# Encoder with relative-bias attention, depthwise convolution and routed expert feed-forward layers

A Trainium2 kernel in raw Bass, and a series of changes to it. Each change is traced through the code, then its result is given.

The kernel runs one instruction stream per engine, and explicit semaphores order the streams. Attention walks over head pairs with two alternating slots for weights, keys and values: TensorE forms scores and transposes into PSUM banks, ScalarE takes exponentials, VectorE normalises, and SP and Pool move data by DMA. The convolution walks over channel chunks, with ScalarE filling `cvec[s]` and the state columns of `u[s]` and VectorE applying the gate and the taps. In the expert layers Pool scatters token rows into `x_sorted`, pairs of experts run in double-buffered turns, overflow blocks run in extra turns on slot 0, and Pool gathers the results from `y_sorted`. Counters such as `u_filled`, `zeros_in`, `y_out` and `extra_end` carry the order between engines and DMAs.

## The inputs

The reference program's inputs, by name, type and shape:

~~~text
x_prompt: float32 [1, 512, 1024]
x_sample: float32 [1, 64, 1024]
cache_attn_k: float32 [1, 1, 128, 16, 64]
cache_attn_v: float32 [1, 1, 128, 16, 64]
cache_conv: float32 [1, 1, 30, 1024]
norm_mix: float32 [2, 1024]
norm_ffn: float32 [2, 1024]
norm_final: float32 [1024]
w_qkv: float32 [1, 1024, 3072]
w_o: float32 [1, 1024, 1024]
rel_table: float32 [1, 16, 257]
w_pw1: float32 [1, 1024, 2048]
b_pw1: float32 [1, 2048]
w_dw: float32 [1, 31, 1024]
b_dw: float32 [1, 1024]
ln_g: float32 [1, 1024]
ln_b: float32 [1, 1024]
w_pw2: float32 [1, 1024, 1024]
b_pw2: float32 [1, 1024]
w_group: float32 [2, 1024, 4]
b_group: float32 [2, 4]
w_router: float32 [2, 1024, 32]
b_router: float32 [2, 32]
w_gate: float32 [2, 32, 1024, 256]
w_up: float32 [2, 32, 1024, 256]
w_down: float32 [2, 32, 256, 1024]
~~~

## The kernel

This version passes the check below. Parts that the changes do not touch are left out, as marked.

~~~python
from contextlib import ExitStack
import concourse.bass as bass
from concourse import mybir
F32 = mybir.dt.float32
I32 = mybir.dt.int32
ALU = mybir.AluOpType
ACT = mybir.ActivationFunctionType
AX = mybir.AxisListType
P = 128
TAPS_HALF = 64
BIG = 3.0e38
class Steps:
    def __init__(self, engine, sem):
        self.engine, self.sem, self.base, self.count = engine, sem, 0, 0
    def done(self, instruction):
        instruction.then_inc(self.sem, 1)
        self.count += 1
        self.engine.wait_ge(self.sem, self.base + self.count)
    def enter(self, turn, per_turn):
        self.base, self.start = turn * per_turn + self.count, self.count
        self.count = 0
    def leave(self, turns, per_turn):
        assert self.count == per_turn, self.count
        self.base, self.count = 0, self.start + turns * per_turn
def encoder(nc, x_prompt, x_sample, cache_attn_k, cache_attn_v, cache_conv,
# ... lines 26 to 29 left out
    SEQ, D = x_prompt.shape[1:]
    DEC = x_sample.shape[1]
    TOKENS = SEQ + DEC
    TILES = SEQ // P + 1
    rows = [P] * (TILES - 1) + [DEC]
    C = D // P
    KEEP, HEADS, HD = cache_attn_k.shape[2:]
    PAIRS = HEADS // 2
    NREL = rel_rev.shape[2]
    CHUNK = TAPS_HALF
    TAPS = w_dw.shape[1]
    STATE = TAPS - 1
    GROUPS = w_group.shape[2]
    EXPERTS = w_router.shape[2]
    PER_GROUP = EXPERTS // GROUPS
    FE = w_gate.shape[3]
    FC = FE // P
    LAYERS = w_gate.shape[0]
    HALF = D // 2
    CAP = P // 2
    EPAIRS = EXPERTS // 2
    MAXQ = (TOKENS - 1) // CAP
    OVER = 2 * ((2 * TOKENS // CAP + 1) // 2)
    OPAIRS = OVER // 2
    RC = GROUPS + EXPERTS
    assert HD == CHUNK == DEC and HEADS * HD == D and KEEP == P and C == 8 and FC == 2
    SCALE = float(HD) ** -0.5
    KCOLS = SEQ + KEEP + DEC
    WIN = 2 * P
    EXT = P - 1 + WIN
    SPAN = STATE + SEQ + STATE + DEC
    OUTS = SPAN - STATE
    UNITS = 2 * TILES
    with ExitStack() as ctx:
        def sb(name, shape, dt=F32):
            return ctx.enter_context(nc.sbuf_tensor(name, shape, dt))
        def sem(name):
            return ctx.enter_context(nc.semaphore(name))
        bank = [ctx.enter_context(nc.psum_tensor(f"bank{i}", [P, 512], F32)) for i in range(8)]
        bias_rows = nc.dram_tensor("bias_rows", [P, HEADS, EXT], F32).ap()
        SLOTS = (EXPERTS + OVER) * CAP
        x_sorted = nc.dram_tensor("x_sorted", [SLOTS, D], F32).ap()
        y_sorted = nc.dram_tensor("y_sorted", [SLOTS, D], F32).ap()
# ... lines 73 to 110 left out
        def cut(flat, sizes):
            out, at = [], 0
            for n in sizes:
                out.append(flat[:, at:at + n])
                at += n
            assert at <= flat.shape[1], (at, flat.shape)
            return out
# ... lines 118 to 149 left out
        NV = TAPS + 5
# ... lines 151 to 180 left out
            def __init__(self, tag, slots=2):
                two = lambda n: [sem(f"{tag}_{n}{s}") for s in range(slots)]
                self.x_in, self.gu_in, self.dn_in, self.y_out = two("x_in"), two("gu_in"), two("dn_in"), two("y_out")
                (self.xt_mm, self.xt_ev_a, self.xt_ev_d, self.gu_mm, self.silu, self.hid, self.ht_mm, self.ht_ev,
                 self.dn_mm, self.y_ev_a, self.y_ev_d) = (
                    sem(f"{tag}_{n}") for n in ("xt_mm", "xt_ev_a", "xt_ev_d", "gu_mm", "silu", "hid", "ht_mm", "ht_ev",
                                                "dn_mm", "y_ev_a", "y_ev_d"))
# ... lines 188 to 222 left out
        def turn_pe(pe, n):
            for j in range(TILES):
# ... lines 225 to 234 left out
                mm.then_inc(turned, 1)
        def turn_copy(eng, copy, n, j, half, done):
            r, at = rows[j], TILES * n + j
            eng.wait_ge(turned, at + 1)
            src = bank[2 * (at % 2) + half][:].rearrange("p (c t) -> p c t", c=4)
            copy(xt[:, 4 * half:4 * half + 4, j * P:j * P + r], src[:, :, 0:r]).then_inc(done, 1)
        def turn_act(act, n):
            for j in range(TILES):
                turn_copy(act, nc.scalar.copy, n, j, 0, turn_ev_a)
        def turn_dve(dve, n):
            for j in range(TILES):
                turn_copy(dve, nc.vector.tensor_copy, n, j, 1, turn_ev_d)
        def wait_x(eng, n, j):
            if n == 0:
                eng.wait_ge(x_in, 32)
            elif n % 2:
                eng.wait_ge(proj_ev, 2 * TILES * (n // 2) + 2 * (j + 1))
            else:
                eng.wait_ge(combined, TILES * (n // 2 - 1) + j + 1)
        GAINS = {0: 1, 1: 2, 2: 3, 3: 5, 4: 6}
        B_PW2_LOAD = 4
        def broadcast(row):
            return bass.AP(row.tensor, row.offset, [[0, P], [1, row.shape[-1]]])
        def xt_tile(c, j):
            return xt[:, c, j * P:j * P + rows[j]]
# ... lines 260 to 280 left out
        def unit(uu):
            h, i = uu % 2, uu // 2 - 1
            if i < 0:
                return h, None, DEC, KEEP + DEC
            return h, i, P, (i + 1) * P
        PT_LEAD = 5
        SC_LEAD = 2
        def attn_pe(pe):
            def project(n, s, k, step):
# ... lines 290 to 300 left out
                if step == 2:
                    pe.wait_ge(os_ev, n)
                    pe.wait_ge(krow_ev, n)
                    for w in range(2):
                        for c in range(C):
                            nc.tensor.matmul(bank[2][:, w * DEC:(w + 1) * DEC], wa[s][:, w, c, :], xt[:, c, SEQ:TOKENS],
                                             start=c == 0, stop=c == C - 1)
                    nc.tensor.transpose(bank[2][:, P:2 * P], kcache[:, s, :], ident[:, :]).then_inc(small_mm, 1)
                if step == 3:
                    pe.wait_ge(q_ev, n + 1)
# ... lines 311 to 321 left out
            def scores(n, s, uu):
                h, i, q, nk = unit(uu)
                g = n * UNITS + uu
                if uu == 0:
                    pe.wait_ge(q_ev, n + 1)
                    pe.wait_ge(k_ev, n + 1)
                    pe.wait_ge(small_ev, n + 1)
                pe.wait_ge(score_free, g - 1 + SC_LEAD)
                q0 = SEQ if i is None else i * P
                k0 = SEQ if i is None else 0
                nc.tensor.matmul(bank[3 + uu % 2][0:q, 0:nk], qz[s][:, h, q0:q0 + q], kt[s][:, k0:k0 + nk],
                                 start=True, stop=True).then_inc(score_mm, 1)
            def turn(n, s, uu):
                h, i, q, nk = unit(uu)
                g = n * UNITS + uu
                pe.wait_ge(probs, g + 1)
                pe.wait_ge(pt_ev, g - 1 + PT_LEAD)
                b = bank[5 + uu % 2]
                for j in range((nk + P - 1) // P):
                    m = min(P, nk - j * P)
                    if i is None and j == 0:
                        nc.tensor.matmul(b[0:m, 0:q], prob[0:q, uu % 5, 0:m], ident[0:q, 0:q], start=True, stop=True)
                        continue
                    mm = nc.tensor.transpose(b[0:m, j * q:(j + 1) * q], prob[0:q, uu % 5, j * P:j * P + m], ident[0:q, 0:q])
                mm.then_inc(pt_mm, 1)
            def values(n, s, k, uu):
                h, i, q, nk = unit(uu)
                g = n * UNITS + uu
                pe.wait_ge(pt_ev, g + 1 + PT_LEAD)
                if uu == 0:
                    pe.wait_ge(v_ev, n + 1)
                    pe.wait_ge(v4_ev, n + 1)
                    pe.wait_ge(vc_in[s], 16 * (k + 1))
                hd = slice(h * HD, (h + 1) * HD)
                if i is None:
                    nc.tensor.matmul(bank[2][hd, 0:DEC], vv[s][:, TILES, hd], pt[:, uu % 2, 0:DEC], start=True, stop=False)
                    mm = nc.tensor.matmul(bank[2][hd, 0:DEC], vv[s][0:DEC, TILES - 1, hd], pt[0:DEC, uu % 2, DEC:2 * DEC],
                                          start=False, stop=True)
                    if uu == 1:
                        mm.then_inc(os_mm, 1)
                    return
                if uu == 2:
                    pe.wait_ge(op_ev, n)
                for j in range(i + 1):
                    mm = nc.tensor.matmul(bank[7][hd, i * P:(i + 1) * P], vv[s][:, j, hd], pt[:, uu % 2, j * P:(j + 1) * P],
                                          start=j == 0, stop=j == i)
                if uu == UNITS - 1:
                    mm.then_inc(op_mm, 1)
            def key_rows(n, s):
                pe.wait_ge(os_ev, n + 1)
                nc.tensor.transpose(bank[2][:, 0:P], kt[s][:, SEQ - KEEP:SEQ], ident[:, :])
                nc.tensor.transpose(bank[2][0:DEC, P:2 * P], kt[s][:, SEQ + KEEP:KCOLS], ident[:, :]).then_inc(krow_mm, 1)
            def pair(n, s, k, more):
                s2, k2 = (s + 1) % 2, k + (s + 1) // 2
# ... lines 376 to 379 left out
                for uu in range(UNITS):
# ... lines 381 to 383 left out
                    if uu >= 1:
                        values(n, s, k, uu - 1)
                    if uu == 2 and more:
                        project(n + 1, s2, k2, 1)
                    if uu == 4:
                        key_rows(n, s)
                    if uu == 6 and more:
                        project(n + 1, s2, k2, 2)
                    if uu == 7 and more:
                        project(n + 1, s2, k2, 3)
                    if uu == 9 and more:
                        project(n + 1, s2, k2, 4)
                values(n, s, k, UNITS - 1)
# ... lines 397 to 401 left out
            with pe.Fori(0, PAIRS // 2 - 1) as it:
                for s in range(2):
                    pair(2 * it + s, s, it, True)
            for s in range(2):
                pair(PAIRS - 2 + s, s, PAIRS // 2 - 1, s == 0)
        def attn_act(act, steps):
            def query_copy(n, s):
                act.wait_ge(q_mm, n + 1)
                for h in range(2):
                    hd = slice(h * HD, (h + 1) * HD)
                    ins = nc.scalar.activation(qz[s][hd, h, 0:SEQ], bank[0][hd, :], ACT.Copy, scale=SCALE)
                ins.then_inc(q_ev, 1)
            def small_copy(n, s):
                act.wait_ge(small_mm, n + 1)
                for h in range(2):
                    hd = slice(h * HD, (h + 1) * HD)
                    nc.scalar.activation(qz[s][hd, h, SEQ:TOKENS], bank[2][hd, 0:DEC], ACT.Copy, scale=SCALE)
                nc.scalar.copy(kt[s][:, SEQ + KEEP:KCOLS], bank[2][:, DEC:2 * DEC])
                nc.scalar.copy(kt[s][:, SEQ:SEQ + KEEP], bank[2][:, P:2 * P]).then_inc(small_ev, 1)
            def key_row_copy(n, s, k):
                act.wait_ge(krow_mm, n + 1)
                act.wait_ge(kv_out[s], 64 * k)
                nc.scalar.copy(k_rows[:, s, 0, :], bank[2][:, 0:P])
                nc.scalar.copy(k_rows[0:DEC, s, 1, :], bank[2][0:DEC, P:2 * P]).then_inc(krow_ev, 1)
            def exps(n, uu):
                h, i, q, nk = unit(uu)
                act.wait_ge(maxed, n * UNITS + uu + 1)
                b = uu % 5
                nc.scalar.activation(prob[0:q, b, 0:nk], prob[0:q, b, 0:nk], ACT.Exp, bias=soft[0:q, 0, b:b + 1],
                                     accum_out=soft[0:q, 1, b:b + 1]).then_inc(exped, 1)
# ... lines 432 to 463 left out
        def attn_dve(dve, steps):
            def key_copy(n, s):
                dve.wait_ge(k_mm, n + 1)
                nc.vector.tensor_copy(kt[s][:, 0:SEQ], bank[1][:]).then_inc(k_ev, 1)
            def value_copy(n, s, k):
                dve.wait_ge(v_mm, n + 1)
                dve.wait_ge(kv_out[s], 64 * k)
                nc.vector.tensor_copy(vv[s][:, 0:TILES - 1, :], bank[0][:].rearrange("p (j n) -> p j n", n=P)).then_inc(v_ev, 1)
            def value4_copy(n, s, k):
                dve.wait_ge(v4_mm, n + 1)
                dve.wait_ge(kv_out[s], 64 * k)
                nc.vector.tensor_copy(vv[s][0:DEC, TILES - 1, :], bank[1][0:DEC, 0:P]).then_inc(v4_ev, 1)
            def add_bias(n, uu):
# ... lines 477 to 492 left out
                nc.vector.tensor_reduce(soft[0:q, 0, b:b + 1], prob[0:q, b, 0:nk], AX.X, ALU.max,
                                        negate=True).then_inc(maxed, 1)
            def normalise(n, uu):
                h, i, q, nk = unit(uu)
                b = uu % 5
                dve.wait_ge(exped, n * UNITS + uu + 1)
                steps.done(nc.vector.reciprocal(soft[0:q, 2, b:b + 1], soft[0:q, 1, b:b + 1]))
                nc.vector.tensor_scalar(prob[0:q, b, 0:nk], prob[0:q, b, 0:nk], soft[0:q, 2, b:b + 1], None,
                                        ALU.mult).then_inc(probs, 1)
            def sample_copy(n):
                dve.wait_ge(os_mm, n + 1)
                nc.vector.tensor_copy(xn_flat[:, dyn(n * TOKENS + SEQ, DEC)], bank[2][:, 0:DEC]).then_inc(os_ev, 1)
            def prompt_copy(n):
                dve.wait_ge(op_mm, n + 1)
                nc.vector.tensor_copy(xn_flat[:, dyn(n * TOKENS, SEQ)], bank[7][:]).then_inc(op_ev, 1)
            def pair(n, s, k, more):
# ... lines 509 to 511 left out
                for uu in range(UNITS):
# ... lines 513 to 515 left out
                    if uu == 3:
                        sample_copy(n)
                        if more:
                            key_copy(n + 1, s2)
                    if uu == 9 and more:
                        value_copy(n + 1, s2, k2)
                        value4_copy(n + 1, s2, k2)
# ... lines 523 to 530 left out
            PER = 2 * UNITS
            with dve.Fori(0, PAIRS // 2 - 1) as it:
                steps.enter(it, PER)
                for s in range(2):
                    pair(2 * it + s, s, it, True)
            steps.leave(PAIRS // 2 - 1, PER)
            for s in range(2):
                pair(PAIRS - 2 + s, s, PAIRS // 2 - 1, s == 0)
        def cols(n):
            return dyn(n * P, P)
        def heads2d(a):
            return a.rearrange("t h d -> t (h d)")
        def attn_sync(sp):
            wq = w_qkv[0].rearrange("(p c) n -> p c n", c=C)
            def load(n, s):
                for w in range(3):
                    sp.dma_start(wa[s][:, w, :, :], wq[:, :, dyn(w * D + n * P, P)]).then_inc(wa_in[s], 16)
                sp.dma_start(kcache[:, s, :], heads2d(cache_attn_k[0, 0])[:, cols(n)]).then_inc(wa_in[s], 16)
            def load_v(n, s):
                sp.dma_start(vv[s][:, TILES, :], heads2d(cache_attn_v[0, 0])[:, cols(n)]).then_inc(vc_in[s], 16)
            for s in range(2):
                load(s, s)
                load_v(s, s)
            sp.dma_start(rel_sb[0:HEADS, P - 1:P - 1 + WIN], rel_rev[0, :, 0:WIN]).then_inc(rel_in, 16)
            sp.wait_ge(rel_ext, 1)
            sp.dma_start(bias_rows.rearrange("r h m -> h r m"),
                         rel_sb[0:HEADS, 0:EXT].unsqueeze(1).to_broadcast([HEADS, P, EXT])).then_inc(rel_out, 16)
            sp.wait_ge(rel_out, 16)
            sp.dma_start(bias, bass.AP(bias_rows.tensor, P - 1, [[HEADS * EXT - 1, P], [EXT, HEADS], [1, WIN]])).then_inc(bias_in, 16)
            sp.dma_start(wo_sb, w_o[0].rearrange("(c p) n -> p c n", p=P)).then_inc(wo_in, 16)
            with sp.Fori(0, PAIRS // 2 - 1) as it:
                for s in range(2):
                    n = 2 * it + s
                    sp.wait_ge(v4_mm, n + 1)
                    load(n + 2, s)
                    sp.wait_ge(os_mm, n + 1)
                    load_v(n + 2, s)
        def attn_pool(pool):
            def store(n, s):
                pool.wait_ge(krow_ev, n + 1)
                pool.wait_ge(v_ev, n + 1)
                pool.wait_ge(v4_ev, n + 1)
                for src, dst in ((k_rows[:, s, 0, :], kp_out[0, 0]), (vv[s][:, TILES - 2, :], vp_out[0, 0])):
                    pool.dma_start(heads2d(dst)[:, cols(n)], src).then_inc(kv_out[s], 16)
                for src, dst in ((k_rows[0:DEC, s, 1, :], ks_out[0, 0]), (vv[s][0:DEC, TILES - 1, :], vs_out[0, 0])):
                    pool.dma_start(heads2d(dst)[KEEP - DEC:KEEP, cols(n)], src).then_inc(kv_out[s], 16)
            with pool.Fori(0, PAIRS // 2) as it:
                for s in range(2):
                    store(2 * it + s, s)
        def router_pe(pe, l):
            pe.wait_ge(turn_ev_a, TILES * (2 * l + 2))
            pe.wait_ge(turn_ev_d, TILES * (2 * l + 2))
# ... lines 583 to 589 left out
            nc.tensor.matmul(bank[5][:, 0:TILES * EXPERTS], lower[:], picked[:].rearrange("p j e -> p (j e)"),
                             start=True, stop=False)
            for back in range(1, TILES):
                nc.tensor.matmul(bank[5][:, back * EXPERTS:TILES * EXPERTS], ones[:],
# ... lines 594 to 598 left out
        def router_act(act, l):
            act.wait_ge(gates_max, l + 1)
            nc.scalar.activation(gsc[:, 1, :, :], gsc[:, 1, :, :], ACT.Exp).then_inc(gates_exp, 1)
            act.wait_ge(second, l + 1)
            nc.scalar.activation(tok[:, 4, :], tok[:, 4, :], ACT.Exp).then_inc(second_exp, 1)
        def router_dve(dve, steps, l):
            V, do = nc.vector, steps.done
            def wide(a, n):
                return a.unsqueeze(2).to_broadcast([P, TILES, n])
            def over_tiles(a):
                return a.unsqueeze(1).to_broadcast([P, TILES, a.shape[1]])
            def first_of(out, values, top, n, tmp):
                do(V.tensor_tensor(out, values, wide(top, n), ALU.is_equal))
                do(V.tensor_tensor(out, out, over_tiles(down_iota[:, 0:n]), ALU.mult))
                do(V.tensor_reduce(tmp, out, AX.X, ALU.max))
                do(V.tensor_tensor(out, out, wide(tmp, n), ALU.is_equal))
# ... lines 615 to 629 left out
            first_of(hot[:, 0, :, :], esc[:, 0, :, :], tok[:, 2, :], EXPERTS, tok[:, 1, :])
            do(V.tensor_scalar(esc[:, 1, :, :], hot[:, 0, :, :], -BIG, None, ALU.mult))
            do(V.tensor_tensor(esc[:, 1, :, :], esc[:, 1, :, :], esc[:, 0, :, :], ALU.add))
            do(V.tensor_reduce(tok[:, 3, :], esc[:, 1, :, :], AX.X, ALU.max))
# ... lines 634 to 639 left out
            dve.wait_ge(second_exp, l + 1)
            do(V.tensor_scalar(tok[:, 6, :], tok[:, 4, :], 1.0, None, ALU.add))
            do(V.tensor_tensor(tok[:, 6, :], tok[:, 6, :], tok[:, 5, :], ALU.mult))
            do(V.reciprocal(gate_w[:, 0, :], tok[:, 6, :]))
# ... lines 644 to 647 left out
            for q in range(MAXQ):
                do(V.tensor_scalar(ecnt[:, 2, :], ecnt[:, 0, :], float(CAP * (q + 1)), None, ALU.is_gt))
                do(V.tensor_tensor(ecnt[:, 1, :], ecnt[:, 1, :], ecnt[:, 2, :], ALU.add))
            do(V.memset(ecnt[:, 3, :], 0.0))
# ... lines 652 to 655 left out
            do(V.tensor_reduce(oexp[:], ocmp[:], AX.X, ALU.add))
            do(V.tensor_scalar(over_expert[:], oexp[:], float(EXPERTS - 1), None, ALU.min))
            do(V.tensor_copy(over_count[:], ecnt[:, 4, EXPERTS - 1:EXPERTS]))
            for k in range(2):
# ... lines 660 to 665 left out
                for q in range(MAXQ):
                    do(V.tensor_scalar(tok[:, 11, :], tok[:, 7, :], float(CAP * (q + 1)), None, ALU.is_ge))
                    do(V.tensor_tensor(tok[:, 10, :], tok[:, 10, :], tok[:, 11, :], ALU.add))
                do(V.tensor_tensor(tok[:, 12, :], tok[:, 9, :], tok[:, 8, :], ALU.subtract))
                do(V.tensor_tensor(tok[:, 12, :], tok[:, 12, :], tok[:, 10, :], ALU.add))
                do(V.tensor_scalar(tok[:, 12, :], tok[:, 12, :], float(EXPERTS - 1), None, ALU.add))
                do(V.tensor_scalar(tok[:, 13, :], tok[:, 10, :], 0.0, None, ALU.is_gt))
                do(V.tensor_tensor(tok[:, 12, :], tok[:, 12, :], tok[:, 13, :], ALU.mult))
                do(V.tensor_tensor(tok[:, 12, :], tok[:, 12, :], tok[:, 8, :], ALU.add))
                do(V.tensor_tensor(tok[:, 12, :], tok[:, 12, :], tok[:, 10, :], ALU.subtract))
                do(V.scalar_tensor_tensor(tok[:, 14, :], tok[:, 12, :], float(CAP), tok[:, 7, :], ALU.mult, ALU.add))
                V.tensor_copy(slot[:, k, :], tok[:, 14, :]).then_inc(routed, 1)
        def scatter_pool(pool, l):
            pool.wait_ge(routed, 2 * (l + 1))
            pool.wait_ge(normed, TILES * (2 * l + 2))
            if l == 0:
                pool.wait_ge(zeros_in, 32)
            for j in range(TILES):
                for k in range(2):
                    pool.indirect_dma_start(x_sorted, bass.IndirectOffsetOnAxis(slot[0:rows[j], k, j:j + 1], 0),
                                            xn[0:rows[j], j, :], None, bounds_check=SLOTS - 1,
                                            oob_is_err=True).then_inc(scattered, 16)
        def gather_pool(pool, l):
            for s in range(2):
                pool.wait_ge(base.y_out[s], 16 * (EPAIRS // 2) * (l + 1))
            pool.wait_ge(extra_end, l + 1)
            pool.wait_ge(scattered, 16 * 2 * TILES * (l + 1))
            for j in range(TILES):
                for k in range(2):
                    dst = (xn, yg)[k]
                    pool.indirect_dma_start(dst[0:rows[j], j, :], None, y_sorted,
                                            bass.IndirectOffsetOnAxis(slot[0:rows[j], k, j:j + 1], 0),
                                            bounds_check=SLOTS - 1, oob_is_err=True).then_inc(gathered[j], 16)
        def combine_dve(dve, steps, l):
            for j in range(TILES):
# ... lines 701 to 706 left out
        def ex_turn_pe(pe, m, i, s, k):
            pe.wait_ge(m.x_in[s], 16 * (k + 1))
            pe.wait_ge(m.xt_ev_a, i)
            pe.wait_ge(m.xt_ev_d, i)
            for c in range(C):
                mm = nc.tensor.transpose(bank[c // 4][:, (c % 4) * P:(c % 4 + 1) * P], xe[s][:, c * P:(c + 1) * P], ident[:])
            mm.then_inc(m.xt_mm, 1)
        def ex_up_pe(pe, m, i, s, k, loads):
# ... lines 715 to 723 left out
        def ex_down_pe(pe, m, i, s, k, loads):
            pe.wait_ge(m.hid, i + 1)
            for c in range(FC):
                mm = nc.tensor.transpose(bank[4][:, c * P:(c + 1) * P], hid[:, c * P:(c + 1) * P], ident[:])
            mm.then_inc(m.ht_mm, 1)
            pe.wait_ge(m.ht_ev, i + 1)
# ... lines 730 to 738 left out
            mm.then_inc(m.dn_mm, 1)
        def ex_turn_copy(eng, copy, m, i, s, half, done):
            eng.wait_ge(m.xt_mm, i + 1)
            copy(xte[s][:, 4 * half:4 * half + 4, :], bank[half][:].rearrange("p (c r) -> p c r", c=4)).then_inc(done, 1)
        def ex_silu_act(act, m, i, s):
            act.wait_ge(m.gu_mm, i + 1)
            act.wait_ge(m.hid, i)
            nc.scalar.activation(sg, bank[2 + s][:, 0:FE], ACT.Silu).then_inc(m.silu, 1)
        def ex_hid_dve(dve, m, i, s):
            dve.wait_ge(m.silu, i + 1)
            nc.vector.tensor_tensor(hid_cp, sg.rearrange("p (q c) -> p q c", c=FC),
                                    bank[2 + s][:, FE:2 * FE].rearrange("p (q c) -> p q c", c=FC), ALU.mult).then_inc(m.hid, 1)
        def ex_ht_dve(dve, m, i):
            dve.wait_ge(m.ht_mm, i + 1)
            nc.vector.tensor_copy(hts, bank[4][:, 0:FE].rearrange("p (c r) -> p c r", c=FC)).then_inc(m.ht_ev, 1)
        def ex_y_copy(eng, copy, m, i, s, k, half, done):
            eng.wait_ge(m.dn_mm, i + 1)
            eng.wait_ge(m.y_out[s], 16 * k)
            copy(ysb[s][:, half * HALF:(half + 1) * HALF], bank[5 + half][:]).then_inc(done, 1)
        def rows_of(a, i):
            return a[dyn(i * P, P), :]
        def turns(eng, body, l, steps=None):
            first = EPAIRS * l
            with eng.Fori(0, EPAIRS // 2 - 1) as it:
                for s in range(2):
                    body(first + 2 * it + s, s, first // 2 + it, 2 * it + s, True)
            for s in range(2):
                body(first + EPAIRS - 2 + s, s, (first + EPAIRS) // 2 - 1, EPAIRS - 2 + s, s == 0)
        def extra_turns(eng, l, body, end=None):
            count = eng.value_load(over_count[0:1, 0:1], min_val=0, max_val=OVER)
            with eng.If(count > 0):
                with eng.Fori(0, OPAIRS) as it:
                    body(it)
                if end is not None:
                    end()
        def experts_pe(pe, l):
            ex_turn_pe(pe, base, EPAIRS * l, 0, EPAIRS // 2 * l)
            def body(i, s, k, local, more):
                ex_up_pe(pe, base, i, s, k, 2)
                if more:
                    ex_turn_pe(pe, base, i + 1, (s + 1) % 2, k + (s + 1) // 2)
                ex_down_pe(pe, base, i, s, k, 1)
            turns(pe, body, l)
            extra = extras[l]
            def further(i):
                ex_turn_pe(pe, extra, i, 0, i)
                ex_up_pe(pe, extra, i, 0, i, 4)
                ex_down_pe(pe, extra, i, 0, i, 2)
            extra_turns(pe, l, further)
        def experts_act(act, l):
            ex_turn_copy(act, nc.scalar.copy, base, EPAIRS * l, 0, 0, base.xt_ev_a)
            def body(i, s, k, local, more):
                ex_silu_act(act, base, i, s)
                if more:
                    ex_turn_copy(act, nc.scalar.copy, base, i + 1, (s + 1) % 2, 0, base.xt_ev_a)
                ex_y_copy(act, nc.scalar.copy, base, i, s, k, 0, base.y_ev_a)
            turns(act, body, l)
            extra = extras[l]
            def further(i):
                ex_turn_copy(act, nc.scalar.copy, extra, i, 0, 0, extra.xt_ev_a)
                ex_silu_act(act, extra, i, 0)
                ex_y_copy(act, nc.scalar.copy, extra, i, 0, i, 0, extra.y_ev_a)
            extra_turns(act, l, further)
        def experts_dve(dve, l):
            ex_turn_copy(dve, nc.vector.tensor_copy, base, EPAIRS * l, 0, 1, base.xt_ev_d)
            def body(i, s, k, local, more):
                ex_hid_dve(dve, base, i, s)
                if more:
                    ex_turn_copy(dve, nc.vector.tensor_copy, base, i + 1, (s + 1) % 2, 1, base.xt_ev_d)
                ex_ht_dve(dve, base, i)
                ex_y_copy(dve, nc.vector.tensor_copy, base, i, s, k, 1, base.y_ev_d)
            turns(dve, body, l)
            extra = extras[l]
            def further(i):
                ex_turn_copy(dve, nc.vector.tensor_copy, extra, i, 0, 1, extra.xt_ev_d)
                ex_hid_dve(dve, extra, i, 0)
                ex_ht_dve(dve, extra, i)
                ex_y_copy(dve, nc.vector.tensor_copy, extra, i, 0, i, 1, extra.y_ev_d)
            extra_turns(dve, l, further)
        def gu_load(sp, l, p, s):
            for w, src in enumerate((w_gate, w_up)):
                sp.dma_start(wgu[s][:, w, :, :, :].rearrange("p e c f -> p e (c f)"),
                             src[l, dyn(2 * p, 2)].rearrange("e (p c) f -> p e (c f)", c=C)).then_inc(base.gu_in[s], 16)
        def dn_load(sp, l, p, s):
            sp.dma_start(wdn[s].rearrange("p e c n -> p e (c n)"),
                         w_down[l, dyn(2 * p, 2)].rearrange("e (p c) n -> p e (c n)", c=FC)).then_inc(base.dn_in[s], 16)
        def first_loads(sp, l, s):
            if s == 0 and l == 0:
                sp.wait_ge(op_ev, PAIRS)
                for b in range(2):
                    sp.wait_ge(kv_out[b], 64 * PAIRS // 2)
            if s == 1:
                sp.wait_ge(proj_ev, 2 * TILES * (l + 1))
            gu_load(sp, l, s, s)
            dn_load(sp, l, s, s)
        def experts_sync(sp, l):
            sp.wait_ge(scattered, 16 * 2 * TILES * (l + 1))
            for s in range(2):
                sp.dma_start(xe[s], rows_of(x_sorted, s)).then_inc(base.x_in[s], 16)
            def body(i, s, k, local, more):
                if local is not None and not isinstance(local, int):
                    sp.wait_ge(base.xt_mm, i + 1)
                    sp.dma_start(xe[s], rows_of(x_sorted, local + 2)).then_inc(base.x_in[s], 16)
                    sp.wait_ge(base.gu_mm, i + 1)
                    gu_load(sp, l, local + 2, s)
                    sp.wait_ge(base.dn_mm, i + 1)
                    dn_load(sp, l, local + 2, s)
                sp.wait_ge(base.y_ev_a, i + 1)
                sp.wait_ge(base.y_ev_d, i + 1)
                sp.dma_start(rows_of(y_sorted, local), ysb[s]).then_inc(base.y_out[s], 16)
            turns(sp, body, l)
            for s in range(2):
                sp.wait_ge(base.y_out[s], 16 * (EPAIRS // 2) * (l + 1))
            extra = extras[l]
            def further(o):
                sp.wait_ge(extra.y_out[0], 16 * o)
                sp.dma_start(xe[0], rows_of(x_sorted, EPAIRS + o)).then_inc(extra.x_in[0], 16)
                for e in range(2):
                    expert = sp.value_load(over_expert[0:1, dyn(2 * o + e, 1)], min_val=0, max_val=EXPERTS - 1)
                    for w, src in enumerate((w_gate, w_up)):
                        sp.dma_start(wgu[0][:, w, e, :, :].rearrange("p c f -> p (c f)"),
                                     src[l, dyn(expert, 1)].rearrange("e (p c) f -> p (e c f)", c=C)).then_inc(extra.gu_in[0], 16)
                    sp.dma_start(wdn[0][:, e, :, :].rearrange("p c n -> p (c n)"),
                                 w_down[l, dyn(expert, 1)].rearrange("e (p c) n -> p (e c n)", c=FC)).then_inc(extra.dn_in[0], 16)
                sp.wait_ge(extra.y_ev_a, o + 1)
                sp.wait_ge(extra.y_ev_d, o + 1)
                sp.dma_start(rows_of(y_sorted, EPAIRS + o), ysb[0]).then_inc(extra.y_out[0], 16)
            def end():
                sp.wait_ge(extras[l].y_out[0], 16 * OPAIRS)
            extra_turns(sp, l, further, end)
            sp.sem_inc(extra_end, 1)
        def conv_sync(sp):
            wp1 = w_pw1[0].rearrange("(p c) n -> p c n", c=C)
            def load(cc, s):
                for w in range(2):
                    sp.dma_start(wp[s][:, w, :, :], wp1[:, :, dyn(w * D + cc * P, P)]).then_inc(wp_in[s], 16)
            for s in range(2):
                load(s, s)
            sp.dma_start(w2, w_pw2[0].rearrange("(c p) n -> p c n", p=P)).then_inc(w2_in, 16)
            sp.dma_start(raw[0:TAPS, :], w_dw[0]).then_inc(raw_in, 16)
            for n, row in enumerate((b_dw[0], ln_g[0], ln_b[0], b_pw1[0, 0:D], b_pw1[0, D:2 * D])):
                sp.dma_start(raw[TAPS + n:TAPS + n + 1, :], row.rearrange("(a n) -> a n", a=1)).then_inc(raw_in, 16)
            first_loads(sp, 1, 0)
            with sp.Fori(0, C // 2 - 1) as it:
                for s in range(2):
                    sp.wait_ge(glu_mm, 2 * it + s + 1)
                    load(2 * it + s + 2, s)
        def conv_small_pe(pe):
            pe.wait_ge(raw_in, 16 * 6)
            for c in range(C):
                mm = nc.tensor.transpose(bank[5][:, c * NV:(c + 1) * NV], raw[0:NV, c * P:(c + 1) * P], ident[0:NV, 0:NV])
            mm.then_inc(raw_mm, 1)
            pe.wait_ge(x_in, 48)
            for c in range(C):
                mm = nc.tensor.transpose(bank[6][:, c * STATE:(c + 1) * STATE], conv_cache[0:STATE, c * P:(c + 1) * P],
                                         ident[0:STATE, 0:STATE])
            mm.then_inc(raw_mm, 1)
        def conv_pe(pe):
# ... lines 897 to 899 left out
            def chunk(n, s, k):
                pe.wait_ge(wp_in[s], 32 * (k + 1))
                pe.wait_ge(glu_done, n)
                for w in range(2):
                    for c in range(C):
                        nc.tensor.matmul(bank[w][:], wp[s][:, w, c, :], xt[:, c, 0:SEQ], start=c == 0, stop=c == C - 1)
                for w in range(2):
                    for c in range(C):
                        mm = nc.tensor.matmul(bank[2][:, w * DEC:(w + 1) * DEC], wp[s][:, w, c, :], xt[:, c, SEQ:TOKENS],
                                              start=c == 0, stop=c == C - 1)
                mm.then_inc(glu_mm, 1)
# ... lines 911 to 914 left out
            for c in range(C):
                mm = nc.tensor.transpose(bank[c // 4][0:2 * STATE, (c % 4) * P:(c % 4 + 1) * P], last_u[:, c, :], ident[:])
            mm.then_inc(last_mm, 1)
            pe.wait_ge(conv_done, C + CONV_LEAD)
# ... lines 919 to 931 left out
            pe.wait_ge(w2_in, 16)
            project_pe(pe, 1, dw, w2)
        def conv_act(act, steps):
            act.wait_ge(raw_mm, 1)
            nc.scalar.copy(chan, bank[5][:, 0:C * NV].rearrange("p (c v) -> p c v", c=C)).then_inc(raw_ev, 1)
            act.wait_ge(raw_mm, 2)
            nc.scalar.copy(state, bank[6][:, 0:C * STATE].rearrange("p (c k) -> p c k", c=C)).then_inc(raw_ev, 1)
            act.wait_ge(raw_ev, 2)
            def fill(n, s):
                act.wait_ge(conv_done, n - 1 + CONV_LEAD)
                nc.scalar.copy(cvec[s], chan_flat[:, dyn(n * NV, NV)])
                nc.scalar.copy(u[s][:, STATE + SEQ:2 * STATE + SEQ],
                               state_flat[:, dyn(n * STATE, STATE)]).then_inc(u_filled, 1)
            def chunk(n, s):
                fill(n, s)
                act.wait_ge(u_filled, n + 1)
                act.wait_ge(glu_mm, n + 1)
                act.wait_ge(glu_done, n)
                g = cvec[s][:, TAPS + 4:TAPS + 5]
                nc.scalar.activation(sig[:, 0:SEQ], bank[1][:], ACT.Sigmoid, bias=g)
                nc.scalar.activation(sig[:, SEQ:TOKENS], bank[2][:, DEC:2 * DEC], ACT.Sigmoid, bias=g).then_inc(sig_done, 1)
                act.wait_ge(glu_done, n + 1)
                nc.scalar.copy(last_flat[:, dyn(2 * n * STATE, STATE)], u[s][:, SEQ:SEQ + STATE])
                nc.scalar.copy(last_flat[:, dyn((2 * n + 1) * STATE, STATE)], u[s][:, SPAN - STATE:SPAN]).then_inc(last_done, 1)
            with act.Fori(0, C // 2) as it:
                for s in range(2):
                    chunk(2 * it + s, s)
            act.wait_ge(last_mm, 1)
            for h in range(2):
                ins = nc.scalar.copy(last_rows[0:2 * STATE, h * HALF:(h + 1) * HALF], bank[h][0:2 * STATE, :])
            ins.then_inc(last_ev, 1)
# ... lines 963 to 970 left out
        CONV_LEAD = 2
        conv_cache = sb("conv_cache", [STATE, D])
        last_rows = raw
        def conv_dve(dve, steps):
            V = nc.vector
# ... lines 976 to 978 left out
            def chunk(n, s):
                a = cvec[s][:, TAPS + 3:TAPS + 4]
                dve.wait_ge(u_filled, n + 1)
                dve.wait_ge(sig_done, n + 1)
                dve.wait_ge(last_done, n)
                V.scalar_tensor_tensor(u[s][:, STATE:STATE + SEQ], bank[0][:], a, sig[:, 0:SEQ], ALU.add, ALU.mult)
                V.scalar_tensor_tensor(u[s][:, SPAN - DEC:SPAN], bank[2][:, 0:DEC], a, sig[:, SEQ:TOKENS],
                                       ALU.add, ALU.mult).then_inc(glu_done, 1)
                dve.wait_ge(glu_done, n + 1)
                w = lambda t: cvec[s][:, t:t + 1]
                steps.done(V.tensor_scalar(acc[s], u[s][:, 0:OUTS], w(0), cvec[s][:, TAPS:TAPS + 1], ALU.mult, ALU.add))
                for t in range(1, TAPS - 1):
                    steps.done(V.scalar_tensor_tensor(acc[s], u[s][:, t:t + OUTS], w(t), acc[s], ALU.mult, ALU.add))
                t = TAPS - 1
                V.scalar_tensor_tensor(xn_flat[:, dyn(n * TOKENS, SEQ)], u[s][:, t:t + SEQ], w(t),
                                       acc[s][:, 0:SEQ], ALU.mult, ALU.add)
                V.scalar_tensor_tensor(xn_flat[:, dyn(n * TOKENS + SEQ, DEC)], u[s][:, SPAN - DEC:SPAN], w(t),
                                       acc[s][:, OUTS - DEC:OUTS], ALU.mult, ALU.add).then_inc(conv_done, 1)
            dve.wait_ge(raw_ev, 2)
            PER = 2 * (TAPS - 1)
# ... lines 999 to 1008 left out
            V.tensor_scalar(sig[:, 0:SEQ], bank[5][:], 1e-5, None, ALU.add)
            V.tensor_scalar(sig[:, SEQ:TOKENS], bank[6][:, 0:DEC], 1e-5, None, ALU.add).then_inc(var_ev, 1)
            dve.wait_ge(std_done, 1)
            steps.done(V.reciprocal(sig[:], sig[:]))
# ... lines 1013 to 1015 left out
        CONSTS = 5
        block = ctx.enter_context(nc.Block())
        @block.sync
        def _(sp):
            xp = x_prompt[0].rearrange("(j p) d -> p j d", p=P)
            sp.dma_start(x[:, 0:TILES - 1, :], xp).then_inc(x_in, 16)
            sp.dma_start(x[0:DEC, TILES - 1, :], x_sample[0]).then_inc(x_in, 16)
            sp.dma_start(gain[:, 0, :], broadcast(norm_mix[0])).then_inc(gain_in, 16)
            attn_sync(sp)
            sp.dma_start(conv_cache[:], cache_conv[0, 0]).then_inc(x_in, 16)
            for l in range(LAYERS):
                sp.wait_ge(normed, TILES * (2 * l + 1))
# ... lines 1028 to 1052 left out
        def _(pool):
            steps = Steps(pool, pool_steps)
            for t, fill, cmp, pat, mult, b in ((ident, 1.0, ALU.not_equal, [[-1, P]], 1, 0),):
                steps.done(pool.memset(t[:], 0.0))
                pool.affine_select(out=t[:], in_=t[:], compare_op=cmp, fill=fill, base=b, pattern=pat,
                                   channel_multiplier=mult).then_inc(ident0, 1)
            steps.done(pool.memset(ones[:], 1.0))
            steps.done(pool.affine_select(out=lower[:], in_=ones[:], compare_op=ALU.is_gt, fill=0.0, base=0,
# ... lines 1061 to 1076 left out
            pool.dma_start(x_sorted.rearrange("(a p) d -> p a d", p=P),
                           gain[:, 1, :].unsqueeze(1).to_broadcast([P, SLOTS // P, D])).then_inc(zeros_in, 16)
            pool.dma_start(y_sorted[EXPERTS * CAP:SLOTS, :].rearrange("(a p) d -> p a d", p=P),
                           gain[:, 1, :].unsqueeze(1).to_broadcast([P, OPAIRS, D])).then_inc(zeros_in, 16)
            attn_pool(pool)
            for l in range(LAYERS):
# ... lines 1083 to 1102 left out
        def _(dve):
            steps = Steps(dve, dve_steps)
            dve.wait_ge(rel_in, 16)
            V = nc.vector
# ... lines 1107 to 1124 left out
        def _(pe):
            pe.wait_ge(ident0, 1)
            turn_pe(pe, 0)
            attn_pe(pe)
# ... lines 1129 to 1139 left out
_INS = ['x_prompt', 'x_sample', 'cache_attn_k', 'cache_attn_v', 'cache_conv', 'norm_mix', 'norm_ffn', 'norm_final',
        'w_qkv', 'w_o', 'rel_table', 'w_pw1', 'b_pw1', 'w_dw', 'b_dw', 'ln_g', 'ln_b', 'w_pw2', 'b_pw2',
        'w_group', 'b_group', 'w_router', 'b_router', 'w_gate', 'w_up', 'w_down']
def kernel(**inputs):
# ... lines 1144 to 1153 left out
    for name in _INS:
# ... lines 1155 to 1159 left out
        args.append(nc.dram_tensor(f"in_{name}", a.shape, mybir.dt.from_np(a.dtype), kind="ExternalInput").ap())
    for i, shape in enumerate(outs):
        args.append(nc.dram_tensor(f"out_{i}", shape, F32, kind="ExternalOutput").ap())
# ... lines 1163 to 1166 left out
~~~

## The check

Each version is built for the chip and then run in the instruction-level simulator with its race detector on. The run must end, and the outputs must be finite and agree with the reference within bounds. A version can fail by a data race (a PSUM bank conflict among them), a semaphore race, a deadlock, NaN or inf, wrong values, a read of memory that it has not written, or a refusal by the build. The simulator fills memory that was never written with NaN and refuses most reads of bytes that still belong to an earlier tile.

## Change 1, to the kernel above

~~~diff
--- before.py
+++ after.py
@@ -339,9 +339,6 @@
                 b = bank[5 + uu % 2]
                 for j in range((nk + P - 1) // P):
                     m = min(P, nk - j * P)
-                    if i is None and j == 0:
-                        nc.tensor.matmul(b[0:m, 0:q], prob[0:q, uu % 5, 0:m], ident[0:q, 0:q], start=True, stop=True)
-                        continue
                     mm = nc.tensor.transpose(b[0:m, j * q:(j + 1) * q], prob[0:q, uu % 5, j * P:j * P + m], ident[0:q, 0:q])
                 mm.then_inc(pt_mm, 1)
             def values(n, s, k, uu):
~~~

The change drops the special case in `turn` that moved the first block of the sample units with a `matmul` against `ident`, so every block now goes through `nc.tensor.transpose`. Two things are to be checked: whether the transpose for `j == 0` writes the same values to the same columns of `b`, and whether `pt_mm` still signals that every block of the unit is in the bank.

For a sample unit, `unit` returns `None` for `i`, with `q` = `DEC` = 64 and `nk` = `KEEP + DEC` = 192, so the loop runs twice. At `j == 0`, `m` is 128 and the transpose writes `b[0:128, 0:64]` from `prob[0:64, uu % 5, 0:128]`, the same slices that the dropped line named. The Trainium skill's page "TensorE: Matmul & The Clock Gate" gives a transpose as a matmul in transpose mode, `in.T @ identity`, and the dropped `matmul` formed `prob.T @ ident`. The values and columns are therefore equal. The prompt units already open the same banks with this call at `j == 0`, and the block at `j == 1` takes columns 64 to 127, so the two blocks do not meet.

After the loop `mm` is the transpose at `j == 1`, as it was with the special case, and it carries `mm.then_inc(pt_mm, 1)`. Matmuls complete in program order on TensorE, so this increment follows the block at `j == 0`. Each sample unit still gives one increment, raised with both blocks in the bank.

Verdict: it passes the check.

Result: the version passed the check.

## Change 2, to the kernel above

~~~diff
--- before.py
+++ after.py
@@ -944,7 +944,6 @@
                                state_flat[:, dyn(n * STATE, STATE)]).then_inc(u_filled, 1)
             def chunk(n, s):
                 fill(n, s)
-                act.wait_ge(u_filled, n + 1)
                 act.wait_ge(glu_mm, n + 1)
                 act.wait_ge(glu_done, n)
                 g = cvec[s][:, TAPS + 4:TAPS + 5]
~~~

The change removes the ScalarE wait on `u_filled` that stood between `fill` and the rest of `chunk` in `conv_act`. Two things are to be checked: whether the copy into `cvec[s]` has completed before the `Sigmoid` activations read `g` as their bias, and whether the vector engine's reads of `u[s]` and `cvec[s]` are still ordered after `fill`.

`fill(n, s)` issues two ScalarE copies. The first writes the `NV` = `TAPS + 5` columns of `cvec[s]`; the second writes into `u[s]` and carries `.then_inc(u_filled, 1)`. The `Sigmoid` activations then read `g = cvec[s][:, TAPS + 4:TAPS + 5]`, the last of those columns. Two waits remain between them. `glu_mm` at `n + 1` counts TensorE's products. `glu_done` at `n` counts chunks up to `n - 1`, whose VectorE code waited for `u_filled` at `n`: that covers fills 0 to `n - 1` and not fill `n`. In chunk 0 the threshold is 0.

Sharing an engine does not close the gap. The Trainium skill's page "VectorE: DVE Perf Modes" reports a same-engine read after write without a semaphore as unsafe, including a ScalarE accumulator output taken as the next operation's `scale`.

On VectorE, `dve.wait_ge(u_filled, n + 1)` still stands ahead of the reads of `u[s]` and `cvec[s]`, so that place holds. The bias read of `cvec[s]` on ScalarE is unordered behind the copy that writes it, which is a data race.

Verdict: it fails with a data race.

Result: the version failed with a data race.

~~~text
RaceCondition: Single-core race (core 0)
READ(ring) without proper synchronization with prior op WRITE(ring) which is Activation instruction #326, but this READ is only synchronized with Activation instructions through #325.
Prior Instruction I-1230 : ACT TensorCopy out=[dt.float32@ring_set+21008:[[24576, 128], [1, 36]]] in=[dt.float32@ring_set:R[Activation_tmp_1237][[24576, 128], [1, 36]]] 
Current Instruction I-1250 : ACT Activation wait:S[glu_done]>=R[Activation_tmp_1225] out=[dt.float32@work_set+5368:[[5952, 128], [1, 512]]] in=[dt.float32@bank1_set:[[512, 128], [1, 512]], dt.float32@ring_set+21043:[[24576, 128], [1, 1]], 1, 0] func=ActivationFunctionType.Sigmoid 
~~~

## Change 3, on top of change 1

~~~diff
--- before.py
+++ after.py
@@ -676,7 +676,7 @@
             pool.wait_ge(routed, 2 * (l + 1))
             pool.wait_ge(normed, TILES * (2 * l + 2))
             if l == 0:
-                pool.wait_ge(zeros_in, 32)
+                pool.wait_ge(zeros_in, 16)
             for j in range(TILES):
                 for k in range(2):
                     pool.indirect_dma_start(x_sorted, bass.IndirectOffsetOnAxis(slot[0:rows[j], k, j:j + 1], 0),
@@ -761,13 +761,11 @@
                     body(first + 2 * it + s, s, first // 2 + it, 2 * it + s, True)
             for s in range(2):
                 body(first + EPAIRS - 2 + s, s, (first + EPAIRS) // 2 - 1, EPAIRS - 2 + s, s == 0)
-        def extra_turns(eng, l, body, end=None):
+        def extra_turns(eng, l, body):
             count = eng.value_load(over_count[0:1, 0:1], min_val=0, max_val=OVER)
             with eng.If(count > 0):
                 with eng.Fori(0, OPAIRS) as it:
                     body(it)
-                if end is not None:
-                    end()
         def experts_pe(pe, l):
             ex_turn_pe(pe, base, EPAIRS * l, 0, EPAIRS // 2 * l)
             def body(i, s, k, local, more):
@@ -848,7 +846,6 @@
                 sp.wait_ge(base.y_out[s], 16 * (EPAIRS // 2) * (l + 1))
             extra = extras[l]
             def further(o):
-                sp.wait_ge(extra.y_out[0], 16 * o)
                 sp.dma_start(xe[0], rows_of(x_sorted, EPAIRS + o)).then_inc(extra.x_in[0], 16)
                 for e in range(2):
                     expert = sp.value_load(over_expert[0:1, dyn(2 * o + e, 1)], min_val=0, max_val=EXPERTS - 1)
@@ -860,9 +857,8 @@
                 sp.wait_ge(extra.y_ev_a, o + 1)
                 sp.wait_ge(extra.y_ev_d, o + 1)
                 sp.dma_start(rows_of(y_sorted, EPAIRS + o), ysb[0]).then_inc(extra.y_out[0], 16)
-            def end():
-                sp.wait_ge(extras[l].y_out[0], 16 * OPAIRS)
-            extra_turns(sp, l, further, end)
+                sp.wait_ge(extra.y_out[0], 16 * (o + 1))
+            extra_turns(sp, l, further)
             sp.sem_inc(extra_end, 1)
         def conv_sync(sp):
             wp1 = w_pw1[0].rearrange("(p c) n -> p c n", c=C)
~~~

The change lowers the `zeros_in` threshold in `scatter_pool` from 32 to 16 and replaces the `extra.y_out[0]` waits in `further` and `end` by one wait closing each iteration. Two things are to be checked: whether every store to `y_sorted` has landed before `extra_end` is raised, and whether `zeros_in` at 16 implies that the fill of `x_sorted` has landed before the scatter.

Each pass of `further(o)` issues one store to `y_sorted`, adding 16 to `extra.y_out[0]`, and now closes with `sp.wait_ge(extra.y_out[0], 16 * (o + 1))`. Exactly o + 1 stores have been issued by then, so the count needs all of them landed. The last pass waits for 16 * `OPAIRS`, and `sp.sem_inc(extra_end, 1)` follows on SP. With `count` at 0 there are no extra stores, and the base stores keep their own waits.

Both fills add 16 to `zeros_in`, so 16 alone could mix parts of the two. The order comes from `attn_pool`. `store(0, 0)` issues four later Pool DMAs, 64 in all on `kv_out[0]`. By the Trainium skill's page "DMA: Bandwidth & Descriptors", all 16 engines post an increment for a Pool DMA, strongly ordered behind that engine's earlier writes. So 64 means both fills have landed. For pair 2, `value_copy` waits for `64 * k` with k = 1 before `v_ev` reaches 3, and Pool waits for `v_ev` at 3 in `store(2, 0)`, ahead of the scatter.

Verdict: it passes the check.

Result: the version passed the check.

## Change 4, to the kernel above

~~~diff
--- before.py
+++ after.py
@@ -851,7 +851,6 @@
                 sp.wait_ge(base.y_out[s], 16 * (EPAIRS // 2) * (l + 1))
             extra = extras[l]
             def further(o):
-                sp.wait_ge(extra.y_out[0], 16 * o)
                 sp.dma_start(xe[0], rows_of(x_sorted, EPAIRS + o)).then_inc(extra.x_in[0], 16)
                 for e in range(2):
                     expert = sp.value_load(over_expert[0:1, dyn(2 * o + e, 1)], min_val=0, max_val=EXPERTS - 1)
@@ -863,9 +862,8 @@
                 sp.wait_ge(extra.y_ev_a, o + 1)
                 sp.wait_ge(extra.y_ev_d, o + 1)
                 sp.dma_start(rows_of(y_sorted, EPAIRS + o), ysb[0]).then_inc(extra.y_out[0], 16)
-            def end():
-                sp.wait_ge(extras[l].y_out[0], 16 * OPAIRS)
-            extra_turns(sp, l, further, end)
+                sp.wait_ge(extra.y_out[0], 16 * (o + 1))
+            extra_turns(sp, l, further)
             sp.sem_inc(extra_end, 1)
         def conv_sync(sp):
             wp1 = w_pw1[0].rearrange("(p c) n -> p c n", c=C)
~~~

The change removes `end` and the wait at the head of `further`, and places a wait for `extra.y_out[0]` at 16 * (o + 1) after each iteration's store. Two things are to be checked: whether all extra stores to `y_sorted` have landed before `sp.sem_inc(extra_end, 1)`, and whether `xe[0]`, `wgu[0]`, `wdn[0]` and `ysb[0]` are free before the next iteration rewrites them.

When `count` is above 0, `further(o)` runs for o from 0 to `OPAIRS - 1` and issues one store to `y_sorted` per pass, worth 16 on `extra.y_out[0]`. The new wait for `16 * (o + 1)` comes when o + 1 stores have been issued, so it needs every one at its full count. After the last pass that is 16 * `OPAIRS`, and only then does SP reach `sp.sem_inc(extra_end, 1)`. All extra stores have landed by then.

On TensorE, `ex_turn_pe` reads `xe[0]`, then `ex_up_pe` and `ex_down_pe` run, and the last matmul carries `mm.then_inc(m.dn_mm, 1)`. Matmuls complete in program order, so `dn_mm` at o + 1 covers the reads of `xe[0]`, `wgu[0]` and `wdn[0]`. `ex_y_copy` waits for that count before it raises `y_ev_a` or `y_ev_d`, and SP waits for both at `o + 1` ahead of the next pass's loads. In the extra turns `ysb[0]` is rewritten only by `ex_y_copy`, after `eng.wait_ge(m.y_out[s], 16 * k)` with k equal to the pass, so the previous store has finished reading it. All four buffers are free.

Verdict: it passes the check.

Result: the version passed the check.
